# A change to a kernel

A Trainium2 kernel in raw Bass. Each change is traced through the code before it is run; then its result is given, and at the end why.

## The inputs

From the reference program:

~~~python
D_MODEL = 1024
BATCH = 1
SEQ = 256
DEPTH = 2
MEM_LEN = 256
HEAD_DIM = 64
LRU_WIDTH = 256
LRU_BLOCKS = 4
LRU_BLOCK = LRU_WIDTH // LRU_BLOCKS
CONV_WIDTH = 4
LRU_C = 8.0
FOX_HEADS = 8
FOX_WIDTH = FOX_HEADS * HEAD_DIM
RET_HEADS = 4
RET_WIDTH = RET_HEADS * HEAD_DIM
MIX_WIDTH = LRU_WIDTH + FOX_WIDTH + RET_WIDTH
SPLIT_SIZES = (LRU_WIDTH, LRU_WIDTH, FOX_WIDTH, FOX_WIDTH, FOX_WIDTH, FOX_HEADS, RET_WIDTH, RET_WIDTH, RET_WIDTH, RET_WIDTH)
IN_WIDTH = sum(SPLIT_SIZES)
CROSS_HEADS = 4
CROSS_HEAD_DIM = D_MODEL // CROSS_HEADS
D_FF = ((8 * D_MODEL + 3 * 256 - 1) // (3 * 256)) * 256
Q_BLOCK = 128
RET_CHUNK = 128
ROPE_THETA = 10000.0
EPS = 1e-6
DEPTH_2 = 1
D_MIX = D_MODEL
N_HEADS = 8
N_KV_HEADS = 2
D_ATTN = N_HEADS * HEAD_DIM
D_KV = N_KV_HEADS * HEAD_DIM
WINDOW = 128
BLOCK = 128
D_GMLP = D_MIX - D_ATTN
CHUNK = 128
N_GMLP_GROUPS = 8
GMLP_GROUP_DIM = D_GMLP // N_GMLP_GROUPS
D_IN = D_ATTN + 2 * D_KV + 2 * D_GMLP
N_EXPERTS = 16
CAPACITY_FACTOR = 2
def setup_inputs(seed=0):
    out = dict(first_inputs(seed))
    for name, value in second_inputs(seed + 1).items():
        if name != "x":
            out[name + "_2"] = value
    return out
def setup_inputs(seed=0):
    import zlib
    import numpy as np
    out = dict(_drawn_inputs(seed))
    spreads = {}
    factors = {'b_rg': 8.0,
     'b_ig': 8.0,
     'post_ffn_g': 3.208,
     'b_ada_2': 6.329,
     'norm_pre_mix_2': 3.564,
     'norm_post_mix_2': 4.075,
     'sink_2': 64.0,
     'sgu_ln_g_2': 21.609,
     'sgu_ln_b_2': 200.0,
     'b_s_2': 5.673,
     'norm_out_attn_2': 5.071,
     'norm_out_gmlp_2': 5.338,
     'norm_post_ffn_2': 4.462}
    for name, (base, spread) in spreads.items():
        noise = np.random.default_rng([zlib.crc32(name.encode()), seed]).standard_normal(out[name].shape)
        drawn = base * np.exp(spread * noise) if base else spread * noise
        out[name] = __import__('jax').numpy.asarray(drawn.astype(out[name].dtype))
    for name, factor in factors.items():
        out[name] = (out[name] * factor).astype(out[name].dtype)
    return out
~~~

## The kernel

This version passes the check below. Parts that the changes do not touch are left out, as marked.

~~~python
from contextlib import ExitStack
import math
import numpy as np
import concourse.bass as bass
from concourse import mybir
F32 = mybir.dt.float32
I32 = mybir.dt.int32
F32R = mybir.dt.float32r
ALU = mybir.AluOpType
ACT = mybir.ActivationFunctionType
AX = mybir.AxisListType
EPS = 1e-6
# ... lines 13 to 22 left out
for _n, _k in (("mem", 8), ("npm2", 8), ("noa2", 4), ("nog2", 4), ("npf2", 8), ("b_ada", 48), ("b_s", 8),
# ... lines 24 to 46 left out
NW = 4
# ... lines 48 to 67 left out
    def at(self, *name):
        family, n = self.value.get(name, (name[0], 1)) if self.first else self.value[name]
        return self.sem(family), n
# ... lines 71 to 75 left out
class Banks:
# ... lines 77 to 79 left out
    def begin(self):
        self.next, self.held, self.n = 0, {}, [0] * 4
    def take(self, name, hold):
        i = self.next % 4
        while i in self.held.values():
            i = (i + 1) % 4
        self.next = i + 1
# ... lines 87 to 105 left out
FILL = {("mix", 0): (("k", 0), ("k", 1), ("k", 2), ("k", 3)), ("post_mix", 0): (("v", 0), ("v", 1), ("v", 2), ("v", 3)),
        ("post_cross", 0): (("k", 0), ("k", 1)), ("post_ffn", 0): (("k", 2), ("k", 3)),
        ("mix", 1): (("v", 0), ("v", 1), ("v", 2)), ("post_mix", 1): (("v", 3),), ("post_cross", 1): (), ("post_ffn", 1): ()}
class Beside:
    def __init__(self):
        self.lanes = [[], []]
    def add(self, *jobs, lane=0):
        self.lanes[lane].extend(jobs)
    def step(self, n=1):
        for _ in range(n):
            for jobs in self.lanes:
                if jobs:
                    try:
                        next(jobs[0])
                    except StopIteration:
                        jobs.pop(0)
    def finish(self, job):
        while any(job in jobs for jobs in self.lanes):
# ... lines 124 to 132 left out
def memory(nc, ctx):
    M = Memory()
    def sb(name, shape, dt=F32, at=ctx):
        return at.enter_context(nc.sbuf_tensor(name, shape, dt))
    M.PS = ctx.enter_context(nc.psum_tensor("PS", [128, 8, 512], F32))
    C1, N1 = sb("C1", [128, NCONST + 512 + 3584]), sb("N1", [128, 4096])
    M.CST, M.AD = C1[:, 0:NCONST], [C1[:, NCONST + 256 * i:NCONST + 256 + 256 * i] for i in range(2)]
    J1 = C1[:, NCONST + 512:NCONST + 512 + 3584]
    M.ID = M.CST[:, 0:128]
    M.XN, M.GA = (N1[:, 2048 * i:2048 * i + 2048].rearrange("p (a b) -> p a b", a=2) for i in range(2))
    M.PP = [J1[:, 512 * i:512 + 512 * i] for i in range(3)]
    M.PQ = [J1[:, 1536 + 512 * i:2048 + 512 * i] for i in range(2)]
    M.JK = J1[:, 2560:3584]
    M.DG, M.D2, M.D3 = (M.JK[:, 256 * i:256 * i + 256] for i in range(1, 4))
    M.TEMP = [M.D2, M.D3, M.JK[:, 0:256]]
    M.SQ = M.JK[:, 256:768]
    M.PT = sb("PT", [128, PC["n"]])
    M.X = sb("X", [128, 2, 1024])
    M.WR = sb("WR", [128, 8, 16])
    M.T = sb("T", [128, 288])
    M.CSN = sb("CSN", [128, 4, 32])
    M.WF = sb("WF", [128, 8, 8])
    M.ONE = sb("ONE", [128, 8], F32R)
    M.FH, M.FL = (sb(n, [128, 64], F32R)[:, 0:64].rearrange("p (a b) -> p a b", a=8) for n in ("FH", "FL"))
    with ExitStack() as first:
        M.S = sb("S", [128, 10240], F32, first)
        M.BD = sb("BD", [128, 4, 128], F32, first)
        M.MEM = [sb(n, [128, 8, 256], F32R, first) for n in ("MEMh", "MEMl")]
        M.HT = [sb(n, [128, 8, 256], F32R, first) for n in ("HTh", "HTl")]
        M.W = sb("W", [128, 2048 * NW], F32, first)
        M.WH = [sb(f"WH{i}", [128, 2048], F32R, first) for i in range(2)]
        M.WL = [sb(f"WL{i}", [128, 2048], F32R, first) for i in range(2)]
        M.MX = [sb(n, [128, 8, 256], F32R, first) for n in ("MXh", "MXl")]
    M.XS = sb("XS", [128, 8, 512])
    M.XP = [sb(f"XP{i}", [128, 2, 1024], F32R) for i in range(2)]
    M.SEL = sb("SEL", [128, 2, 512], F32R)
    sb("under", [128, 1024])
    WB = sb("WB", [128, BIG * 5])
    M.SLG = sb("SLG", [128, 2, 512])
    M.HF = N1[:, 0:2048].rearrange("p (a b) -> p a b", a=8)
    M.YA = N1[:, 0:2048].rearrange("p (a b) -> p a b", a=2)
    M.W1 = N1[:, 2048:3072].rearrange("p (a b) -> p a b", a=4)
    M.PLACE = [(10240 + BIG * i, 10240 + BIG * i + BIG) for i in range(5)]
    M.PLACE.insert(1, None)
    M.BIG = [WB[:, BIG * i:BIG * i + BIG] for i in range(5)]
# ... lines 178 to 183 left out
    M.GB = view(9216, 1024)
    M.XN1, M.XE = view(7168, 2, 1024), view(2048, 2, 1024)
    M.QT, M.KT, M.V = view(0, 4, 256), view(1024, 4, 256), view(2048, 2, 512)
    M.XC, M.LY = view(3072, 2, 256), view(3584, 2, 256)
    M.A1, M.A2, M.A3, M.A4 = (view(4096 + 512 * i, 2, 256) for i in range(4))
    M.LX = view(5120, 2, 259)
    M.RQ, M.RK, M.RV, M.RG = (view(6144 + 512 * i, 2, 256) for i in range(4))
    M.QR, M.KR, M.S1 = view(8192, 2, 256), view(8704, 2, 256), view(9216, 2, 256)
    M.R1, M.R2 = (v.rearrange("p (t h f) -> p t h f", t=2, h=4) for v in (M.DG, M.D2))
    M.ZF = [v[0:8, :] for v in (M.DG, M.D2, M.D3, M.JK[:, 0:256])]
    M.CN = M.MX[0][0:72, 6, :]
    M.ANG = M.S[:, 9216:9280].rearrange("p (t f) -> p t f", t=2)
    M.TURNS = M.S[:, 9280:9344].rearrange("p (t f) -> p t f", t=2)
    M.REST = M.S[:, 9344:9472].rearrange("p (s t f) -> p s t f", s=2, t=2)
    M.CQ, M.TMP = view(0, 8, 256), view(0, 2, 1024)
    M.CV, M.CK = M.XN, N1[:, 2048:4096].rearrange("p (a b) -> p a b", a=8)
    M.A = [view(512 * i, 2, 256) for i in range(2)]
    M.AW = [view(3072 + 2048 * i, 8, 256) for i in range(2)]
    M.K2, M.V2 = view(1024, 2, 256), view(1536, 2, 128)
    M.VG, M.UG = view(1792, 2, 512), view(2816, 2, 512)
    M.G1, M.G2 = view(3840, 2, 512), view(4864, 2, 512)
    M.WS, M.LN = view(5888, 8, 128), view(6912, 2, 512)
    M.AT, M.GM = view(7936, 2, 512), view(8960, 2, 512)
    M.HD = [view(4096 + 704 * i, 704) for i in range(2)]
    M.HH = [view(5504 + 704 * i, 22, 32) for i in range(2)]
    M.SG = [view(6912 + 256 * i, 256) for i in range(2)]
    M.R4 = two(M.D3)
    M.DN = [view(8192 + 1024 * i, 2, 512) for i in range(2)]
    M.small, at = {}, 0
# ... lines 213 to 217 left out
        M.small[name] = M.T[:, at:at + n]
        at += n
    return M
def tensor_program(e, C):
    up, at, same, M = C.sig.up, C.sig.at, C.sig.same, C.M
    PS, HT, MX, MEM, X, S = M.PS, M.HT, M.MX, M.MEM, M.X, M.S
# ... lines 224 to 241 left out
    def unit(name, l, kind, n, off=0):
        m = C.units.add(name, l, kind, n, off)
        i = m % 2
        e.wait_ge(*at("low", m))
        a = 8 if kind == "cols" else 2
        return m, [x[i][:, :].rearrange("p (a b) -> p a b", a=a) for x in (M.WH, M.WL)]
    def proj_t(name, l, n, src, to, off=0, norm=None):
        m, u = unit(name, l, "cols", n, off)
        ps = two(take(to, hold=True))
        for j in range(2):
            for k in range(8):
                if norm and j == 0 and k % 2 == 0:
                    e.wait_ge(*at("biased_low", k + 1) if norm == ("mix2",) else free("turn", norm, k))
                ins = mm3(ps[:, j, :], part(u, slice(None), k, slice(128 * j, 128 * j + 128)), part(src, slice(None), k),
# ... lines 256 to 261 left out
    def proj_r(name, l, n, src, to, off=0):
        m, u = unit(name, l, "cols", n, off)
        ps = two(take(to, hold=True))
        for j in range(2):
            for k in range(8):
                ins = mm3(ps[:, j, :], part(src, slice(None), k, slice(128 * j, 128 * j + 128)), part(u, slice(None), k),
# ... lines 268 to 273 left out
    def y_unit(name, l, n, src, y, of=None, start=False, last=False):
        m, u = unit(name, l, "rows", n)
        for t in range(2):
            for h in range(2):
                for k in range(2):
                    if start and k == 0 and of:
                        e.wait_ge(*at("yfree", *of, t, h))
                    ins = mm3(PS[:, 2 * t + h, :], part(src, slice(None), k, slice(128 * t, 128 * t + 128)),
                              part(u, slice(None), k, slice(512 * h, 512 * h + 512)), start and k == 0, last and k == 1)
                if last and not (t and h):
                    ins.then_inc(*up("yfull", *y, t, h))
            if t:
                ins.then_inc(*up("unit", m))
            beside.step()
        if last:
            same(("yfull", *y, 1, 1), ("unit", m))
            same(("y", *y), ("unit", m))
        return m
    def out_unit(name, l, n, y, **kw):
        return y_unit(name, l, n, part(MX, slice(None), slice(2 * n, 2 * n + 2)), y, **kw)
    def turning(name, srcs, chunks):
        for k0 in range(0, chunks, 2):
            ps = two(take(("turn", name, k0)))
            for k in range(2):
                for t in range(2):
                    o, i = ps[:, k, 128 * t:128 * t + 128], srcs[t][:, 128 * (k0 + k):128 * (k0 + k) + 128]
# ... lines 300 to 307 stand in the diff
    def pre_norm(name, eighths=False):
        for t in range(2):
            e.wait_ge(*at("scaled_first", name, t))
            for k0 in range(0, 8, 2):
                use = ("turn", name, k0)
                if eighths or k0 == 4:
                    e.wait_ge(*at("scaled_second", name, t))
                if t == 0:
                    take(use, hold=True)
                ps = two(PS[:, 4 + C.banks.uses[use][0], :])
                for k in range(k0, k0 + 2):
                    i = M.XE[:, t, :].rearrange("p (q k) -> p k q", k=8)[:, k, :] if eighths else M.XN1[:, t, 128 * k:128 * k + 128]
                    ins = e.transpose(ps[:, k - k0, 128 * t:128 * t + 128], i, M.ID)
                if t:
                    ins.then_inc(*up("full", *use))
                    drop(use)
    def fill(l, kind, n):
        if kind == "k":
            proj_t("w_ck", l, n, MEM, ("k", l, n))
        else:
            proj_r("w_cv", l, n, MEM, ("v", l, n))
    def norm_after(place, name, layer):
# ... lines 330 to 335 left out
        nrm = norming(name)
        next(nrm)
        for u in units[:-1]:
            fill(layer, *u)
        beside.add(nrm)
        fill(layer, *units[-1])
        beside.finish(nrm)
# ... lines 343 to 356 left out
    def mixer(l):
        def forget():
# ... lines 359 to 361 left out
            for k in range(8):
                ins = mm3(ps[0:8, 0:256], (M.FH[:, k, :], M.FL[:, k, :]), part(HT, slice(None), k), k == 0, k == 7)
# ... lines 364 to 366 left out
            yield
            yield
        def parameters():
            for _ in range(8):
                yield
        def recurrence():
            for _ in range(4):
                yield
            e.wait_ge(*at("bd", l))
            e.wait_ge(*at("conv", l))
            for g in range(2):
                ps = two(take(("gate", l, g)))
                for c in range(2):
                    ins = mm(ps[:, c, :], M.BD[:, 2 * g + c, :], M.XC[:, c, :], True, True)
                ins.then_inc(*up("full", "gate", l, g))
                yield
            for _ in range(6):
                yield
        proj_t("w_in", l, 0, HT, ("lx", l), norm=("mix", l))
# ... lines 386 to 392 stand in the diff
        proj_t("w_in", l, 4, HT, ("kk", l, 0))
        proj_r("w_in", l, 6, HT, ("vv", l, 0))
        beside.finish(fg)
        def scores(h):
            c, po = h // 2, 64 * (h % 2)
            ps = PS[:, 0, :]
            if h:
                e.wait_ge(*at("sc_out", l, h - 1))
            elif l:
                e.wait_ge(*at("yfree", "ffn", l - 1, 0, 0))
            if h % 4 == 0:
                e.wait_ge(*free("q", l, h // 4))
                e.wait_ge(*free("kk", l, h // 4))
            if h == 0:
                e.wait_ge(*at("forget", l))
                e.wait_ge(*at("one_hot"))
            one = M.ONE[0:72, h:h + 1].broadcast_to([72, 128])
            for t in range(2):
                o, nk = ps[:, 0:128] if t == 0 else ps[:, 128:384], 128 * (t + 1)
# ... lines 412 to 414 left out
        def turned(h):
# ... lines 416 to 419 left out
            elif l:
                e.wait_ge(*at("yfree", "ffn", l - 1, 0, 1))
# ... lines 422 to 425 left out
        def values(h):
# ... lines 427 to 430 left out
            elif h % 2 == 0 and l:
                e.wait_ge(*at("yfree", "ffn", l - 1, 1, c))
# ... lines 433 to 469 left out
        proj_t("w_in", l, 3, HT, ("q", l, 1))
        heads(1)
        proj_t("w_in", l, 5, HT, ("kk", l, 1))
        heads(2)
        proj_r("w_in", l, 7, HT, ("vv", l, 1))
        heads(3)
        proj_r("w_in", l, 8, HT, ("rq", l), off=8)
        heads(4)
        proj_r("w_in", l, 9, HT, ("rk", l), off=8)
        heads(5)
        proj_r("w_in", l, 10, HT, ("rv", l), off=8)
        heads(6)
        proj_r("w_in", l, 11, HT, ("rg", l), off=8)
        heads(7)
        if l == 0:
            beside.finish(memory)
            e.wait_ge(*free("turn", ("mem",), 6))
        f0, f1, *late = FILL[("mix", l)]
# ... lines 488 to 490 left out
        for w, src in (("tq", M.RQ), ("tk", M.RK)):
            for _ in turning((w, l), [src[:, 0, :], src[:, 1, :]], 2):
# ... lines 493 to 497 left out
        y = ("mix", l)
# ... lines 499 to 522 left out
    def cross(l):
        def query(n):
            proj_t("w_cq", l, n, HT, ("cq", l, n), norm=("cross", l) if n == 0 else None)
# ... lines 526 to 556 left out
        y = ("cross", l)
        query(0)
        for i in range(6):
# ... lines 560 to 565 left out
            if i >= 4:
                e.wait_ge(*free("co", l, i - 4))
                out_unit("w_co", l, i - 4, y, of=("mix", l), start=i == 4)
# ... lines 569 to 571 left out
                C.units.order.append(("ada", 12 * l + i - 1))
        e.wait_ge(*free("co", l, 2))
        out_unit("w_co", l, 2, y)
        e.wait_ge(*free("co", l, 3))
        out_unit("w_co", l, 3, y, last=True)
    def ffn(l):
        y = ("ffn", l)
        def down(n):
            e.wait_ge(*at("hid", l, n))
            i = n % 4
            m = y_unit("w_down", l, n, part(MX, slice(None), slice(2 * i, 2 * i + 2)), y, of=("cross", l), start=n == 0, last=n == 10)
            same(("down", l, n), ("unit", m))
        for n in range(11):
            proj_t("w_gate", l, n, HT, ("g", l, n), norm=("ffn", l) if n == 0 else None)
            ada_sum(12 * l + n)
            proj_t("w_up", l, n, HT, ("u", l, n))
            if n > 1:
                down(n - 2)
            if n < 10:
                C.units.order.append(("ada", 12 * l + n + 2))
# ... lines 592 to 597 stand in the diff
        norm_after(("post_mix", l), ("cross", l), l)
        cross(l)
        norm_after(("post_cross", l), ("ffn", l), 1)
        ffn(l)
        if l == 0:
            norm_after(("post_ffn", 0), ("mix", 1), 1)
    def second():
        pre_norm(("mix2",))
        for n in range(2):
            proj_t("w_in_2", 0, n, HT, ("q2", n), norm=("mix2",) if n == 0 else None)
        m, u = unit("w_in_2", 0, "cols", 2)
        ps = take(("kv2",))
        for k in range(8):
            mm3(ps[:, 0:256], part(u, slice(None), k, slice(0, 128)), part(HT, slice(None), k), k == 0, k == 7)
        for t in range(2):
            for k in range(8):
                ins = mm3(ps[:, 256 + 128 * t:384 + 128 * t], part(HT, slice(None), k, slice(128 * t, 128 * t + 128)),
                          part(u, slice(None), k, slice(128, 256)), k == 0, k == 7)
        ins.then_inc(*up("unit", m))
# ... lines 617 to 654 left out
        for j, (name, n) in enumerate((("v", 0), ("v", 1), ("u", 0), ("u", 1))):
            proj_r("w_in_2", 0, (5, 6, 3, 4)[j], HT, (name + "g", n))
# ... lines 657 to 668 left out
        for _ in turning(("gm",), [M.GM[:, 0, :], M.GM[:, 1, :]], 4):
# ... lines 670 to 673 left out
        out_unit("w_out_2", 0, 2, y, of=("ffn", 1), start=True)
        e.wait_ge(*at("scaled", ("at",), 0))
        for _ in turning(("at",), [M.AT[:, 0, :], M.AT[:, 1, :]], 4):
# ... lines 677 to 794 left out
def scalar_program(e, C):
    up, at, M, K = C.sig.up, C.sig.at, C.M, C.M.small
    PS, HT, MX, MEM, X = M.PS, M.HT, M.MX, M.MEM, M.X
# ... lines 798 to 802 left out
    def par(name, i=0, n=1):
        a = PC[name][0] + i
        return M.PT[:, a:a + n]
    def high(m):
        e.wait_ge(*at(f"w{m % NW}", m))
        if m >= 2:
            e.wait_ge(*at("unit", m - 2))
        e.activation(M.WH[m % 2][:, :], M.W[:, 2048 * (m % NW):2048 * (m % NW) + 2048], ACT.Copy).then_inc(*up("high", m))
        done.add(m)
    def ahead():
# ... lines 813 to 815 left out
    def early():
        m = here + 1
        if m < len(units) and m not in done:
            high(m)
    def unit(between=None, *args):
        nonlocal here
        ahead()
        here += 1
        if between:
            between(*args)
        beside.step(2)
    def full(*use):
        e.wait_ge(*at("full", *use))
        i, _ = C.banks.uses[use]
        return PS[:, 4 + i, :]
    def squares(name, src, ready):
        for t in range(2):
            for h in range(2):
                e.wait_ge(*at(*ready, t, h))
                e.activation(M.XN1[:, t, 512 * h:512 * h + 512], src[:, t, 512 * h:512 * h + 512], ACT.Square, scale=1.0 / 32,
                             accum_out=K["ss4"][:, 2 * t + h:2 * t + h + 1]).then_inc(*up("sq", name, t, h))
    def scaled(name, src=X, dst=M.XN1):
        for t in range(2):
            e.wait_ge(*at("rstd", name, t))
            e.activation(dst[:, t, 512:1024], src[:, t, 512:1024], ACT.Copy, scale=K["rs"][:, t:t + 1]).then_inc(
                *up("scaled_second", name, t))
    def turning(name, dst, first, chunks, gain):
        for k0 in range(0, chunks, 2):
            ps = two(full("turn", name, k0))
            for k in (k0, k0 + 1):
# ... lines 846 to 855 stand in the diff
            pass
    def post_squares(y, src=None):
        for t in range(2):
            for h in range(2):
                e.wait_ge(*at("yfull", *y, t, h))
                if t or h:
                    e.wait_ge(*at("ysq", *y, *((t, 0) if h else (0, 1))))
                i = PS[:, 2 * t + h, :] if src is None else src[:, t, 512 * h:512 * h + 512]
                e.activation(M.SQ, i, ACT.Square, scale=1.0 / 32, accum_out=K["ss4"][:, 2 * t + h:2 * t + h + 1]).then_inc(
                    *up("ysq", *y, t, h))
    def fill_out(l, kind, n):
        if kind == "k":
            e.activation(M.CK[:, 2 * n:2 * n + 2, :], two(full("k", l, n)), ACT.Copy).then_inc(*freed("k", l, n))
        else:
            e.activation(M.CV[:, :, 256 * n:256 * n + 256], two(full("v", l, n)), ACT.Copy).then_inc(*freed("v", l, n))
    def norm_after(place, nrm, layer):
        units = FILL[place]
        if len(units) < 2:
            early()
            next(nrm)
# ... lines 876 to 878 left out
            run_all(nrm)
            return
        unit()
        next(nrm)
# ... lines 883 to 886 left out
        beside.add(nrm)
        unit()
        fill_out(layer, *units[-1])
        beside.finish(nrm)
    def parameters():
        e.wait_ge(*at("par"))
        for l in range(2):
            e.activation(K["sp2"][:, 2 * l:2 * l + 2], par(f"lam{l}", 0, 2), ACT.Abs).then_inc(*step("act_step"))
# ... lines 895 to 901 left out
        e.activation(K["cs"], par("c", 0, 8), ACT.Tanh, scale=0.5).then_inc(*up("c_tanh"))
# ... lines 903 to 909 left out
    def mixer(l):
# ... lines 911 to 948 left out
            yield
            yield
            e.wait_ge(*at("a_sq", l))
            e.activation(flat(M.A3), flat(M.A3), ACT.Sqrt).then_inc(*up("a_root", l))
            yield
            yield
            yield
            yield
            e.wait_ge(*at("lru_out", l))
            e.activation(MX[0][:, 0:2, :], M.A2, ACT.Copy).then_inc(*up("lru_high", l))
        def q_out(n):
            e.activation(M.QT[:, 2 * n:2 * n + 2, :], two(full("q", l, n)), ACT.Copy, scale=0.125).then_inc(*freed("q", l, n))
        def k_out(n):
            e.activation(M.KT[:, 2 * n:2 * n + 2, :], two(full("kk", l, n)), ACT.Copy).then_inc(*freed("kk", l, n))
        def v_out(n):
            e.activation(M.V[:, :, 256 * n:256 * n + 256], two(full("vv", l, n)), ACT.Copy).then_inc(*freed("vv", l, n))
        unit()
        unit()
        e.activation(M.LY, two(full("ly", l)), ACT.Copy).then_inc(*freed("ly", l))
# ... lines 968 to 974 stand in the diff
        unit()
        k_out(0)
        unit()
        v_out(0)
        beside.finish(fg)
        def scores(h):
            P = M.PP[(12 * l + h) % 3]
            e.wait_ge(*at("nmx", l, h))
            for t in range(2):
                o, c = (P[:, 0:128], P[:, 128:384])[t], 2 * h + t
                ins = e.activation(o, o, ACT.Exp, bias=K["nmx"][:, c:c + 1], accum_out=K["sms"][:, c:c + 1])
            ins.then_inc(*up("exp", l, h))
        def turned(h):
            e.wait_ge(*at("pt", l, h))
            if h >= 2:
                e.wait_ge(*at("pv", l, h - 2))
            e.activation(M.PQ[h % 2][:, 0:384], PS[:, 1, 0:384], ACT.Copy).then_inc(*up("pt_out", l, h))
            if h == 7:
                C.sig.same(("yfree", "heads", l, 0, 1), ("pt_out", l, h))
# ... lines 994 to 1025 left out
        e.activation(M.S1, ps, ACT.Tanh, scale=0.5).then_inc(*up("rg_tanh", l))
        f0, f1, *late = FILL[("mix", l)]
        if l == 0:
            beside.finish(memory)
# ... lines 1030 to 1039 left out
        next(last)
# ... lines 1041 to 1047 left out
    def cross(l):
# ... lines 1049 to 1067 left out
        def values(h):
            ps = two(full("co", l, h))
            if h == 0:
                e.wait_ge(*at("y", "mix", l))
# ... lines 1072 to 1086 left out
    def ffn(l):
        for n in range(11):
            A, i = M.A[n % 2], n % 4
            unit()
            unit()
            g = two(full("g", l, n))
            if n >= 2:
                e.wait_ge(*at("hid", l, n - 2))
            e.activation(flat(A), flat(g), ACT.Tanh, scale=0.5).then_inc(*up("f_tanh", l, n))
            if n > 1:
                unit()
            e.wait_ge(*free("u", l, n))
            if n < 4:
                e.wait_ge(*at("y", "cross", l))
            else:
                e.wait_ge(*at("down", l, n - 4))
            e.activation(MX[0][:, 2 * i:2 * i + 2, :], A, ACT.Copy).then_inc(*up("f_hi", l, n))
        unit()
        unit()
    e.wait_ge(*at("set"))
    e.activation(K["warm"], K["zero"], ACT.Square).then_inc(*step("act_step"))
    squares(("mix", 0), X, ("x",))
# ... lines 1109 to 1117 stand in the diff
        norm_after(("post_mix", l), norming(("cross", l), par(f"pre_cross{l}", 0, 8), ("x", "mix", l)), l)
        cross(l)
        post_squares(("cross", l))
        norm_after(("post_cross", l), norming(("ffn", l), par(f"pre_ffn{l}", 0, 8), ("x", "cross", l)), 1)
        ffn(l)
        post_squares(("ffn", l))
        if l == 0:
            norm_after(("post_ffn", 0), norming(("mix", 1), par("pre_mix1", 0, 8), ("x", "ffn", 0)), 1)
    early()
    def second():
        nonlocal here
        squares(("mix2",), X, ("x", "ffn", 1))
        scaled(("mix2",))
        for k0 in range(0, 8, 2):
            for k in (k0, k0 + 1):
                e.wait_ge(*free("turn", ("mix2",), k0))
                e.activation(HT[0][:, k, :], M.TEMP[k % 3], ACT.Copy).then_inc(*up("hi", ("mix2",), k))
        for n in range(2):
            unit()
            e.activation(M.QT[:, 2 * n:2 * n + 2, :], two(full("q2", n)), ACT.Copy, scale=0.125).then_inc(*freed("q2", n))
        ahead()
# ... lines 1139 to 1163 left out
        for name, dst in (("v", M.VG), ("u", M.UG)):
            for n in range(2):
# ... lines 1166 to 1168 left out
                y = dst[:, :, 256 * n:256 * n + 256]
# ... lines 1170 to 1178 left out
        e.activation(M.XN[:, 0, 0:512], M.GM[:, 0, :], ACT.Square, accum_out=K["ss4"][:, 0:1]).then_inc(*up("gm_sq"))
        beside.finish(heads)
        run_all(turning(("gm",), MX, 4, 4, par("nog2", 0, 4)))
        e.wait_ge(*free("o2", 7))
        e.activation(M.XN[:, 0, 0:512], M.AT[:, 0, :], ACT.Square, accum_out=K["ss4"][:, 0:1]).then_inc(*up("at_sq"))
        unit()
        run_all(turning(("at",), MX, 0, 4, par("noa2", 0, 4)))
# ... lines 1186 to 1190 left out
    squares(("exp",), X, ("x", "mix2"))
    scaled(("exp",), X, M.XE)
# ... lines 1193 to 1225 left out
def vector_program(e, C):
    up, at, M, K = C.sig.up, C.sig.at, C.M, C.M.small
    PS, HT, MX, MEM, X = M.PS, M.HT, M.MX, M.MEM, M.X
# ... lines 1229 to 1233 left out
    def par(name, i=0, n=1):
        a = PC[name][0] + i
        return M.PT[:, a:a + n]
# ... lines 1237 to 1244 left out
    def low(m):
        i = m % 2
        e.wait_ge(*at("high", m))
        e.tensor_tensor(M.WL[i][:, :], M.W[:, 2048 * (m % NW):2048 * (m % NW) + 2048], M.WH[i][:, :].bitcast(F32),
                        ALU.subtract).then_inc(*up("low", m))
        done.add(m)
    def ahead():
        for m in range(here, min(here + 2, len(units))):
            if m not in done:
                low(m)
    def unit(between=None, *args):
        nonlocal here
        ahead()
        here += 1
        if between:
            between(*args)
        beside.step(2)
    def full(*use):
        e.wait_ge(*at("full", *use))
        i, _ = C.banks.uses[use]
        return PS[:, 4 + i, :]
    def mean_square(name, ready, t, out):
        e.wait_ge(*ready)
        stt(K["ms"][:, t:t + 1], K["ss4"][:, 2 * t:2 * t + 1], EPS, K["ss4"][:, 2 * t + 1:2 * t + 2], ALU.add, ALU.add).then_inc(
            *up(out, *name, t))
    def norm_head(name, src=X, dst=M.XN1):
        for t in range(2):
            mean_square((name,), at("sq", name, t, 1), t, "ms")
            e.wait_ge(*at("rstd", name, t))
            ts(dst[:, t, 0:512], src[:, t, 0:512], K["rs"][:, t:t + 1], None, ALU.mult).then_inc(*up("scaled_first", name, t))
    def turning(name, dst, first, chunks, gain):
        for k0 in range(0, chunks, 2):
            ps = two(full("turn", name, k0))
            e.wait_ge(*at("hi", name, k0 + 1))
            for k in (k0, k0 + 1):
                g = 1.0 if gain is None else gain[:, k:k + 1]
# ... lines 1281 to 1295 stand in the diff
                else:
                    e.wait_ge(*at("ysq", *y, t, 0))
                c = slice(512 * h, 512 * h + 512)
                i = PS[:, 2 * t + h, :] if src is None else src[:, t, c]
                g = gain[:, c]
                e.tensor_tensor(tmp[:, t, c], i, g, ALU.mult).then_inc(*up("yfree", *y, t, h))
            e.wait_ge(*at("prs", *y, t))
            for h in range(2):
                c = slice(512 * h, 512 * h + 512)
                e.wait_ge(*at("yfree", *y, t, h))
                stt(X[:, t, c], tmp[:, t, c], K["rs2"][:, t:t + 1], X[:, t, c], ALU.mult, ALU.add).then_inc(*up("x", *y, t, h))
    def modulation(i):
        acc, w = M.AD[i % 2], M.AW[i % 2]
        e.wait_ge(*at(f"aw{i % 2}", i))
        if i > 1:
            e.wait_ge(*at("ada_sum", ADA[i - 2]))
        if i == 0:
            e.wait_ge(*at("cs"))
        ts(acc, w[:, 0, :], K["cs"][:, 0:1], None, ALU.mult).then_inc(*step())
        for k in range(1, 8):
            if k % 2 == 0:
                yield
            own()
            stt(acc, w[:, k, :], K["cs"][:, k:k + 1], acc, ALU.mult, ALU.add).then_inc(*(up("ada_acc", ADA[i]) if k == 7 else step()))
        yield
    def ada_sum(i):
        n = ADA[i]
        e.wait_ge(*at("ada_sum", n))
        i, _ = C.banks.uses[("ada", n)]
# ... lines 1325 to 1330 left out
        if sec < 2:
            s = 8 * sec + 2 * j
            o, b, i = K["MT"][:, s:s + 2], par("b_ada", s, 2), ps[:, 0:2]
        else:
            o, b, i = (v[32 * j:32 * j + 32] for v in (K["MT"][:, 8 * sec - 8:8 * sec], par("b_ada", 8 * sec, 8), ps[:, 0:8]))
        stt(o, i, 1.0 if sec in (1, 4) else 0.0, b, ALU.add, ALU.add).then_inc(*freed("ada", n))
    def norm_after(place, nrm):
        units = FILL[place]
        if len(units) < 2:
            next(nrm)
            for _ in units:
                unit()
            run_all(nrm)
            return
        unit()
        next(nrm)
        for _ in units[1:-1]:
            unit()
        beside.add(nrm)
        unit()
        beside.finish(nrm)
    def parameters():
        e.wait_ge(*at("par"))
        for l in range(2):
            ts(K["sp1"][:, 2 * l:2 * l + 2], par(f"lam{l}", 0, 2), -1.0, 0.0, ALU.mult, ALU.max)
# ... lines 1356 to 1370 left out
        for l in range(2):
            ts(K["hb"][:, 4 * l:4 * l + 2], par(f"b_rg{l}", 0, 2), 0.5, None, ALU.mult)
            ins = ts(K["hb"][:, 4 * l + 2:4 * l + 4], par(f"b_ig{l}", 0, 2), 0.5, None, ALU.mult)
# ... lines 1374 to 1376 left out
        stt(K["cs"], K["cs"], 1.0, par("c", 0, 8), ALU.add, ALU.mult).then_inc(*step())
# ... lines 1378 to 1415 left out
    def mixer(l):
        ZF = M.ZF
        def forget():
# ... lines 1419 to 1423 left out
            else:
                e.wait_ge(*at("y", "ffn", 0))
# ... lines 1426 to 1447 left out
        def recurrence():
            e.wait_ge(*free("lx", l))
            for c in range(2):
                o = M.XC[:, c, :]
                w = [par(f"conv_w{l}", 2 * j + c) for j in range(4)]
                ts(o, M.LX[:, c, 3:259], w[3], par(f"conv_b{l}", c), ALU.mult, ALU.add).then_inc(*step())
# ... lines 1454 to 1480 left out
            own()
            stt(flat(M.A3), flat(M.A3), 1.0, flat(M.A2), ALU.add, ALU.mult).then_inc(*up("a_sq", l))
            yield
            e.wait_ge(*at("a_root", l))
            stt(flat(M.A4), flat(M.A4), 0.5, flat(M.A3), ALU.mult, ALU.mult).then_inc(*step())
            yield
            own()
            for c in range(2):
                e.tensor_tensor_scan(M.A2[:, c, :], M.A1[:, c, :], M.A4[:, c, :], 0.0, ALU.mult, ALU.add).then_inc(*step())
                yield
            own()
            stt(flat(M.A2), flat(M.A2), 0.5, flat(M.LY), ALU.mult, ALU.mult).then_inc(*up("lru_out", l))
            e.wait_ge(*at("lru_high", l))
            e.tensor_tensor(MX[1][:, 0:2, :], M.A2, MX[0][:, 0:2, :].bitcast(F32), ALU.subtract).then_inc(*up("lru", l))
        unit()
        ps = two(full("lx", l))
        e.memset(M.LX[:, :, 0:3], 0.0)
        e.tensor_copy(M.LX[:, :, 3:259], ps).then_inc(*freed("lx", l))
        unit()
# ... lines 1500 to 1506 stand in the diff
        beside.finish(fg)
        def maxima(h):
            P, col = M.PP[(12 * l + h) % 3], 2 * h
            ps = PS[:, 0, :]
            e.wait_ge(*at("scores", l, h))
            if h >= 3:
                e.wait_ge(*at("pt", l, h - 3))
            for t, (a, b, m) in enumerate(((0, 128, C_MASK + 128), (128, 384, C_MASK))):
                ins = e.tensor_tensor_reduce(P[:, a:b], ps[:, a:b], M.CST[:, m:m + b - a if t else m + 128], 1.0, NEG, ALU.add, ALU.max,
                                             K["mxx"][:, col + t:col + t + 1])
            ins.then_inc(*up("sc_out", l, h))
            if h == 7:
                same(("yfree", "heads", l, 0, 0), ("sc_out", l, h))
            e.wait_ge(*at("sc_out", l, h))
            ts(K["nmx"][:, col:col + 2], K["mxx"][:, col:col + 2], -1.0, None, ALU.mult).then_inc(*up("nmx", l, h))
        def probabilities(h):
            P, col = M.PP[(12 * l + h) % 3], 2 * h
            e.wait_ge(*at("exp", l, h))
            e.reciprocal(K["rcp"][:, col:col + 2], K["sms"][:, col:col + 2]).then_inc(*step())
# ... lines 1526 to 1555 left out
        def retained():
            i, _ = C.banks.uses[("ry", l)]
# ... lines 1558 to 1561 left out
            e.tensor_reduce(K["s80"], y8, AX.X, ALU.add).then_inc(*step())
# ... lines 1563 to 1567 left out
            e.tensor_reduce(K["s82"], groups(M.A4), AX.X, ALU.add).then_inc(*step())
# ... lines 1569 to 1576 left out
            for _ in range(6):
# ... lines 1578 to 1584 left out
        if l == 0:
            beside.finish(memory)
        heads(7)
        for w, dst in (("tq", M.QR), ("tk", M.KR)):
            ps = two(full("turn", (w, l), 0))
            for k in range(2):
                ins = ts(dst[:, k, :], ps[:, k, :], 1.0, 0.0, ALU.mult, ALU.add)
# ... lines 1592 to 1601 left out
        next(last)
        beside.add(last)
        unit()
        for _ in FILL[("mix", l)][2:]:
            unit()
        beside.finish(last)
        unit()
    def cross(l):
        def scores(h):
            P, col = M.PP[h % 3], 2 * h
            ps = two(full("cs", l, h))
            e.tensor_reduce(K["mxx"][:, col:col + 2], ps, AX.X, ALU.max).then_inc(*step())
            own()
            ts(K["nmx"][:, col:col + 2], K["mxx"][:, col:col + 2], -1.0, None, ALU.mult).then_inc(*up("cnmx", l, h))
            e.wait_ge(*free("cs", l, h))
            e.reciprocal(K["rcp"][:, col:col + 2], K["sms"][:, col:col + 2]).then_inc(*step())
            own()
            for t in range(2):
                o = P[:, 256 * t:256 * t + 256]
                ins = ts(o, o, K["rcp"][:, col + t:col + t + 1], None, ALU.mult)
            ins.then_inc(*up("cprobs", l, h))
        def values(h):
            ps = two(full("co", l, h))
            e.wait_ge(*at("co_high", l, h))
# ... lines 1626 to 1638 stand in the diff
                unit()
            if i >= 2:
                values(i - 2)
        unit()
        unit()
# ... lines 1644 to 1650 stand in the diff
            unit()
            next(job)
            g, u = flat(two(full("g", l, n))), flat(two(full("u", l, n)))
            e.wait_ge(*at("f_tanh", l, n))
            stt(flat(A), flat(A), 1.0, g, ALU.add, ALU.mult).then_inc(*freed("g", l, n))
            next(job)
            if n > 1:
                unit()
            next(job)
            e.wait_ge(*free("g", l, n))
            stt(flat(A), flat(A), 0.5, u, ALU.mult, ALU.mult).then_inc(*freed("u", l, n))
            e.wait_ge(*at("f_hi", l, n))
            e.tensor_tensor(MX[1][:, 2 * i:2 * i + 2, :], A, MX[0][:, 2 * i:2 * i + 2, :].bitcast(F32), ALU.subtract).then_inc(
                *up("hid", l, n))
# ... lines 1665 to 1691 stand in the diff
        nonlocal here
        e.wait_ge(*free("ada", 23))
        e.tensor_tensor(K["gs"][:, 0:8], par("npm2", 0, 8), K["MT"][:, 8:16], ALU.mult)
        e.tensor_tensor(K["gs"][:, 8:16], par("npf2", 0, 8), K["MT"][:, 24:32], ALU.mult).then_inc(*up("gs"))
        norm_head(("mix2",))
        e.wait_ge(*at("gs"))
        for k0 in range(0, 8, 2):
            ps = two(full("turn", ("mix2",), k0))
            for k in (k0, k0 + 1):
                if k >= 3:
                    e.wait_ge(*at("biased_low", k - 3))
                ins = ts(M.TEMP[k % 3], ps[:, k - k0, :], K["gs"][:, k:k + 1], K["MT"][:, k:k + 1], ALU.mult, ALU.add)
            ins.then_inc(*freed("turn", ("mix2",), k0))
            for k in (k0, k0 + 1):
                e.wait_ge(*at("hi", ("mix2",), k))
                e.tensor_tensor(HT[1][:, k, :], M.TEMP[k % 3], HT[0][:, k, :].bitcast(F32), ALU.subtract).then_inc(*up("biased_low", k))
        e.wait_ge(*at("gb", "mix2"))
        e.tensor_tensor(M.GA[:, 0, :], M.GA[:, 0, :], M.GB, ALU.mult).then_inc(*up("ga_mix"))
        unit()
        unit()
        ahead()
# ... lines 1713 to 1718 left out
        def scores(h):
# ... lines 1720 to 1725 left out
            e.tensor_reduce(K["mxx"][:, col:col + 2], two(P), AX.X, ALU.max).then_inc(*step())
# ... lines 1727 to 1746 left out
        for name, dst in (("v", M.VG), ("u", M.UG)):
            for n in range(2):
# ... lines 1749 to 1751 left out
                y = dst[:, :, 256 * n:256 * n + 256]
# ... lines 1753 to 1776 left out
        for t in range(2):
            ps = full("sgu", t)
            o = M.GM[:, t, :]
            e.tensor_tensor(o.rearrange("p (g c) -> p g c", g=8), ps.rearrange("p (g c) -> p g c", g=8),
                            par("b_s", 0, 8).unsqueeze(2).broadcast_to([128, 8, 64]), ALU.add).then_inc(*freed("sgu", t))
# ... lines 1782 to 1784 left out
        def half_head(name, src, square, rs):
            e.tensor_tensor_reduce(M.XN[:, 1, 0:512], src[:, 1, :], src[:, 1, :], 1.0, 0.0, ALU.mult, ALU.add,
# ... lines 1787 to 1791 left out
            for t in (1, 0):
                e.wait_ge(*at("rstd", name, t))
                ts(src[:, t, :], src[:, t, :], rs[:, t:t + 1], None, ALU.mult).then_inc(*up("scaled", name, t))
# ... lines 1795 to 1797 left out
        run_all(turning(("gm",), MX, 4, 4, par("nog2", 0, 4)))
# ... lines 1799 to 1801 left out
        run_all(turning(("at",), MX, 0, 4, par("noa2", 0, 4)))
# ... lines 1803 to 1806 left out
        post_norm(("mix2",), M.GA[:, 0, :])
    second()
    norm_head(("exp",), X, M.XE)
# ... lines 1810 to 1819 left out
    e.tensor_reduce(K["amx"], lg, AX.X, ALU.max).then_inc(*step())
# ... lines 1821 to 1831 left out
    for _ in range(4):
# ... lines 1833 to 1853 left out
    e.tensor_tensor(M.GA[:, 1, :], M.GA[:, 1, :], M.GB, ALU.mult).then_inc(*up("ga_moe"))
    for k in range(1, 8, 2):
        ts(M.XS[:, k, :], full("xs", k), K["gs"][:, 8 + k:9 + k], K["MT"][:, 16 + k:17 + k], ALU.mult, ALU.add).then_inc(*freed("xs", k))
    for ex in range(16):
# ... lines 1858 to 1869 left out
        for hf in range(2):
# ... lines 1871 to 1873 left out
            for t in range(2):
                o = M.YA[:, t, 512 * hf:512 * hf + 512]
                e.wait_ge(*at("full", "scat", ex, hf, t))
                if ex < 15:
                    i, _ = C.banks.uses[("scat", ex, hf, t)]
# ... lines 1879 to 1889 left out
    post_norm(("moe",), M.GA[:, 1, :], M.YA, M.YA)
def gpsimd_program(e, C):
    up, at, M, K, D = C.sig.up, C.sig.at, C.M, C.M.small, C.D
# ... lines 1893 to 1903 left out
    def gain(row, *to):
        e.dma_start(M.GB, row.broadcast_to([128, 1024])).then_inc(*up("gb", *to, by=16))
# ... lines 1906 to 1909 left out
    for l in range(2):
        rstd(("mix", l))
        e.wait_ge(*free("turn", ("mix", l), 6))
# ... lines 1913 to 1919 left out
        if l == 0:
            e.dma_start(M.WR[:, :, :], D["w_router_2"][0].rearrange("(p k) n -> p k n", k=8)).then_inc(*up("wr", by=16))
            rstd(("mem",))
# ... lines 1923 to 1939 left out
        gain(D["post_mix_g"][l:l + 1, :], "mix", l)
        post_rstd(("mix", l))
        rstd(("cross", l))
        e.wait_ge(*at("x", "mix", l, 1, 1))
        gain(D["post_cross_g"][l:l + 1, :], "cross", l)
        post_rstd(("cross", l))
        rstd(("ffn", l))
        e.wait_ge(*at("x", "cross", l, 1, 1))
        gain(D["post_ffn_g"][l:l + 1, :], "ffn", l)
        if l:
            e.wait_ge(*at("y", "cross", 1))
# ... lines 1951 to 1953 left out
        post_rstd(("ffn", l))
    e.wait_ge(*at("x", "ffn", 1, 1, 1))
    gain(D["norm_post_mix_2"][0:1, :], "mix2")
# ... lines 1957 to 1975 left out
    gain(D["norm_post_ffn_2"][0:1, :], "moe")
# ... lines 1977 to 1985 left out
def sync_program(e, C, out):
    up, at, same, M, K, D = C.sig.up, C.sig.at, C.sig.same, C.M, C.M.small, C.D
    units = C.units.all
    def load_unit(m):
        name, l, kind, n, off = units[m]
        w, a = D[name][l], 8
        src = w[:, 256 * n + off:256 * n + off + 256] if kind == "cols" else w[256 * n:256 * n + 256, :]
        if kind == "rows":
            a = 2
        if m >= NW:
            e.wait_ge(*at("low", m - NW))
        e.dma_start(M.W[:, 2048 * (m % NW):2048 * (m % NW) + 2048].rearrange("p (a b) -> p a b", a=a),
                    src.rearrange("(k p) n -> p k n", p=128)).then_inc(*up(f"w{m % NW}", m, by=16))
    def load_modulation(i):
        e.wait_ge(*(at("ada_acc", ADA[i - 2]) if i % 12 > 1 else at("y", "mix", i // 12)))
        n = ADA[i]
        e.dma_start(M.AW[i % 2], D["w_ada_2"][0][:, 256 * n:256 * n + 256].rearrange("(k p) n -> p k n", p=128)).then_inc(
            *up(f"aw{i % 2}", i, by=16))
    for t in range(2):
        e.dma_start(M.X[:, t, :], D["x"][0, 128 * t:128 * t + 128, :]).then_inc(*up(f"x{t}", by=16))
# ... lines 2006 to 2017 stand in the diff
        for h in range(2):
            same(("mem", t, h), (f"mem{t}",))
    for what, i in C.units.order[NW - 1:]:
        if what == "unit":
            load_unit(i)
        else:
            load_modulation(i)
    n = len(units)
    nbuf = len(M.BIG)
    c = 0
    def buffer():
        nonlocal c
        i = c % nbuf
        if c >= nbuf:
            e.wait_ge(*at("chunk", c - nbuf))
        elif M.PLACE[i] is None:
            e.wait_ge(*C.free("o2", 7))
        else:
            lo, hi = M.PLACE[i]
            e.wait_ge(*at("full", "v", 1, 3))
            e.wait_ge(*at("full", "ug", 1))
            for m in range(n - NW, n):
                if 18944 + 2048 * (m % NW) < hi and 18944 + 2048 * (m % NW + 1) > lo:
                    e.wait_ge(*at("low", m))
# ... lines 2042 to 2051 left out
    for t in range(2):
        for h in range(2):
            e.wait_ge(*at("x", "moe", t, h))
        e.dma_start(out[0, 128 * t:128 * t + 128, :], M.X[:, t, :]).then_inc(*up("out", t, by=16))
    e.wait_ge(*at("out", 1))
class Shared:
    def __init__(self, M, D, sig):
        self.M, self.D, self.sig = M, D, sig
# ... lines 2060 to 2064 left out
    def freed(self, *use):
        i, _ = self.banks.uses[use]
        return self.sig.sem(f"bank{i}"), 1
def program(nc, D, out):
    with ExitStack() as ctx:
        C = Shared(memory(nc, ctx), D, Signals(nc, ctx))
# ... lines 2071 to 2079 left out
        def _(e):
            tensor_program(e, C)
        @block.scalar
        def _(e):
            scalar_program(e, C)
        @block.vector
        def _(e):
            vector_program(e, C)
        @block.gpsimd
        def _(e):
            gpsimd_program(e, C)
        @block.sync
        def _(e):
            sync_program(e, C, out)
_DIRECT = ["x", "mem", "post_mix_g", "w_in", "w_rg", "w_ig", "w_out", "post_cross_g", "w_cq",
# ... lines 2095 to 2097 left out
def layout(inputs):
    g = {k: np.ascontiguousarray(inputs[k]) for k in _DIRECT}
    def rows(a):
# ... lines 2101 to 2104 left out
    for l in range(2):
        parts += [rows(inputs[n][l]) for n in ("pre_mix_g", "pre_cross_g", "pre_ffn_g", "conv_w", "conv_b", "b_rg", "b_ig",
                                               "lru_lambda")]
    parts += [rows(inputs["mem_norm_g"]), rows(inputs["norm_pre_mix_2"]), rows(inputs["norm_out_attn_2"]),
              rows(inputs["norm_out_gmlp_2"]), eighths(inputs["norm_pre_ffn_2"])]
    for s in range(6):
        parts.append((eighths if s in (3, 4) else rows)(np.asarray(inputs["b_ada_2"])[0, 1024 * s:1024 * s + 1024]))
    parts += [
              rows(inputs["b_s_2"]), rows(inputs["c_2"])]
# ... lines 2114 to 2131 left out
~~~

## The check

Each version is built for the chip and then run in the instruction-level simulator with its race detector on. The run must end, and the outputs must be finite and agree with the reference within bounds. A version can fail by a data race, a semaphore race, a deadlock, NaN or inf, wrong values, a read of memory that it has not written, or a refusal by the build. The simulator fills memory that was never written with NaN and refuses most reads of bytes that still belong to an earlier tile.

## Change 1, to the kernel above

~~~diff
--- before.py
+++ after.py
@@ -300,8 +300,9 @@
                     ins = e.transpose(o, i, M.ID)
             ins.then_inc(*up("full", "turn", name, k0))
             yield
-    def norming(name, rows=M.XN1):
-        yield
+    def norming(name, rows=M.XN1, pad=0):
+        for _ in range(1 + pad):
+            yield
         e.wait_ge(*at("scaled_first", name, 1))
         e.wait_ge(*at("scaled_second", name, 1))
         yield from turning(name, [rows[:, 0, :], rows[:, 1, :]], 8)
@@ -386,7 +387,7 @@
         proj_t("w_in", l, 1, HT, ("ly", l))
         fg, rec = forget(), recurrence()
         beside.add(fg, rec)
-        memory = norming(("mem",), M.XN)
+        memory = norming(("mem",), M.XN, 2)
         if l == 0:
             beside.add(parameters(), memory, lane=1)
         proj_t("w_in", l, 2, HT, ("q", l, 0))
@@ -592,6 +593,7 @@
         down(9)
         ada_sum(12 * l + 11)
         down(10)
+    e.wait_ge(*at("id"))
     pre_norm(("mix", 0))
     for l in range(2):
         mixer(l)
@@ -846,10 +848,12 @@
                 g = 1.0 if gain is None else gain[:, k:k + 1]
                 e.activation(dst[0][:, first + k, :], ps[:, k - k0, :], ACT.Identity, scale=g).then_inc(*up("hi", name, k))
             yield
-    def norming(name, gain, ready, src=X, dst=HT, rows=M.XN1):
+    def norming(name, gain, ready, src=X, dst=HT, rows=M.XN1, pad=0):
         squares(name, src, ready)
         yield
         scaled(name, src, rows)
+        for _ in range(pad):
+            yield
         yield from turning(name, dst, 0, 8, gain)
     def run_all(job):
         for _ in job:
@@ -968,7 +972,7 @@
         fg, rec = forget(), recurrence()
         beside.add(fg, rec)
         if l == 0:
-            memory = norming(("mem",), par("mem", 0, 8), ("mem",), M.XN, MEM, M.XN)
+            memory = norming(("mem",), par("mem", 0, 8), ("mem",), M.XN, MEM, M.XN, 2)
             beside.add(parameters(), memory, lane=1)
         unit()
         q_out(0)
@@ -1109,9 +1113,9 @@
     scaled(("mix", 0))
     high(0)
     here = 0
-    early()
     e.wait_ge(*at("par"))
     run_all(turning(("mix", 0), HT, 0, 8, par("pre_mix0", 0, 8)))
+    early()
     for l in range(2):
         mixer(l)
         post_squares(("mix", l))
@@ -1281,15 +1285,18 @@
                 ins = stt(dst[1][:, first + k, :], ps[:, k - k0, :], g, dst[0][:, first + k, :].bitcast(F32), ALU.mult, ALU.subtract)
             ins.then_inc(*freed("turn", name, k0))
             yield
-    def norming(name, gain, dst=HT, *rows):
+    def norming(name, gain, dst=HT, *rows, pad=0):
         norm_head(name, *rows)
-        yield
+        for _ in range(1 + pad):
+            yield
         yield from turning(name, dst, 0, 8, gain)
     def run_all(job):
         for _ in job:
             pass
-    def post_norm(y, gain, src=None, tmp=M.TMP):
+    def post_norm(y, gain, src=None, tmp=M.TMP, between=None):
         for t in range(2):
+            if t and between:
+                between()
             for h in range(2):
                 if h:
                     mean_square(y, at("ysq", *y, t, 1), t, "pms")
@@ -1500,7 +1507,7 @@
         fg, rec = forget(), recurrence()
         beside.add(fg, rec)
         if l == 0:
-            memory = norming(("mem",), par("mem", 0, 8), MEM, M.XN, M.XN)
+            memory = norming(("mem",), par("mem", 0, 8), MEM, M.XN, M.XN, pad=2)
             beside.add(parameters(), memory, lane=1)
         for _ in range(3):
             unit()
@@ -1626,13 +1633,13 @@
             e.tensor_tensor(MX[1][:, 2 * h:2 * h + 2, :], ps, MX[0][:, 2 * h:2 * h + 2, :].bitcast(F32), ALU.subtract).then_inc(
                 *freed("co", l, h))
         unit()
-        job = modulation(12 * l)
+        jobs = [modulation(12 * l + i) for i in range(2)]
         for i in range(6):
             if i < 4:
                 scores(i)
-            else:
-                next(job)
-                next(job)
+            if i >= 2:
+                for _ in range(2):
+                    next(jobs[i // 2 - 1])
             if i + 1 < 4:
                 unit()
             if i >= 4:
@@ -1644,7 +1651,7 @@
     def ffn(l):
         for n in range(11):
             A, i = M.A[n % 2], n % 4
-            job = modulation(12 * l + n + 1)
+            job = modulation(12 * l + n + 1) if n else iter(range(4))
             unit()
             next(job)
             ada_sum(12 * l + n)
@@ -1665,27 +1672,27 @@
         unit()
         ada_sum(12 * l + 11)
         unit()
+    nrm = norming(("mix", 0), par("pre_mix0", 0, 8))
+    next(nrm)
+    low(0)
     e.wait_ge(*at("id"))
     for i in range(2):
         ins = e.tensor_copy(M.ONE[64 * i:64 * i + 64, :], M.ID[0:64, 0:8])
     ins.then_inc(*up("one_hot"))
-    nrm = norming(("mix", 0), par("pre_mix0", 0, 8))
-    next(nrm)
-    low(0)
     e.wait_ge(*at("par"))
     run_all(nrm)
     for l in range(2):
         mixer(l)
         e.wait_ge(*at("gb", "mix", l))
-        post_norm(("mix", l), M.GB)
+        post_norm(("mix", l), M.GB, between=None if l else ahead)
         norm_after(("post_mix", l), norming(("cross", l), par(f"pre_cross{l}", 0, 8)))
         cross(l)
         e.wait_ge(*at("gb", "cross", l))
-        post_norm(("cross", l), M.GB)
+        post_norm(("cross", l), M.GB, between=None if l else ahead)
         norm_after(("post_cross", l), norming(("ffn", l), par(f"pre_ffn{l}", 0, 8)))
         ffn(l)
         e.wait_ge(*at("gb", "ffn", l))
-        post_norm(("ffn", l), M.GB)
+        post_norm(("ffn", l), M.GB, between=None if l else ahead)
         if l == 0:
             norm_after(("post_ffn", 0), norming(("mix", 1), par("pre_mix1", 0, 8)))
     def second():
@@ -2006,12 +2013,14 @@
         for h in range(2):
             same(("x", t, h), (f"x{t}",))
     e.dma_start(M.CST[:, 0:128], D["consts"][:, 0:128]).then_inc(*up("id", by=16))
+    load_unit(0)
     e.dma_start(M.PT[:, :], D["params"]).then_inc(*up("par", by=16))
-    for m in range(NW - 1):
-        load_unit(m)
     e.dma_start(K["posf"].bitcast(I32), D["positions_t"]).then_inc(*up("sm", 0, by=16))
     e.dma_start(K["bf"][0:8, :], D["fox_b_t"]).then_inc(*up("sm", 1, by=16))
     e.dma_start(K["snk"], D["sink_2"].broadcast_to([128, 8])).then_inc(*up("sm", by=16))
+    e.wait_ge(*at("w0", 0))
+    for m in range(1, NW - 1):
+        load_unit(m)
     e.dma_start(M.CST[:, 128:NCONST], D["consts"][:, 128:NCONST]).then_inc(*up("cst", by=16))
     for t in range(2):
         e.dma_start(M.XN[:, t, :], D["mem"][0, 128 * t:128 * t + 128, :]).then_inc(*up(f"mem{t}", by=16))
~~~

### Trace

1. The diff, in its order.
- Tensor `norming` gains `pad`: 1+pad empty steps before its transposes. Memory norm gets 2.
- Tensor waits for `id` before the first `pre_norm`.
- Scalar `norming` gains `pad` empty steps between `scaled` and `turning`; memory gets 2.
- Scalar `early()` moves behind the first `turning`.
- Vector `norming` gains `pad`; `post_norm` gains `between`, called before t=1.
- Vector `cross` runs modulations 12l and 12l+1 over i=2..5; `ffn` uses a dummy iterator at n=0. Touches AD[0..1], AW[0..1], `aw0`, `aw1`, `ada_acc`.
- Vector start: `norm_head` and `low(0)` go before the `id` wait and the ONE copies.
- `post_norm` of the three layer-0 norms passes `ahead`.
- Sync: unit 0 loads before params; units 1 and 2 load after a wait on `w0`, behind three small loads.

2. Do the padded generators stay aligned across engines? Tensor: resumes 1, 2, 3 are empty, resume 4 does turn 0, then 5, 6, 7 do turns 2, 4, 6, and 8 stops. Scalar: resume 1 `squares`, 2 `scaled` and the first pad yield, 3 the second pad yield, 4 turn 0. Vector: resume 1 `norm_head`, with yields at 1, 2, 3; resume 4 turn 0. All three agree. The shift is two steps, which is one unit, since Scalar and Vector call `beside.step(2)` per unit, so the position inside a unit keeps its parity.

3. Is there room before the finish? Lane 1 holds `parameters` then memory. Tensor's `parameters` yields 8 times and stops at step 9. Memory then has steps 10 to 16, with turns at 13, 14, 15, 16, and stops at 17. Ten units follow the `beside.add` (w_in 2,4,6,3,5,7,8,9,10,11), so at least 20 steps. `beside.finish(memory)` would drain any rest. The yields of the other two `parameters` bodies are partly left out, but they are unchanged.

4. Could the shifted turns jam the four banks? A sample, ignoring other takers: kk1=0, vv1=1, rq=2, t0=3, t2=0, rk=1, t4=2, t6=3. t4 needs rq freed. Its consumer follows the steps of unit rq, and t4 is consumed in unit rk's steps, later on the consumers too. t6 needs t0 freed, which comes earlier still. No cycle there. The gate takes interleave as well and are not in this sample.

5. Does the later memory norm meet other data? `squares` still writes XN1 (S 7168..9216) at step 10, well before RV (7168) is filled in the rv unit, and `scaled` still runs at step 11. Only transposes of XN and writes to MEM move. MEM is first read by Tensor in `fill`, after `beside.finish(memory)` and `free("turn", ("mem",), 6)`. CK lies in N1[2048:4096], away from XN at 0..2048. Closed.

6. Who orders M.ID for the first transposes? Before, Vector waited for `id` ahead of `norm_head`, so `scaled_first` carried that order. Now `norm_head` comes first and the inheritance is gone. The added `e.wait_ge(*at("id"))` stands directly before `pre_norm(("mix", 0))`, and every later transpose is behind it on the same sequencer. ONE is read in `scores` after `at("one_hot")`, still incremented by the second copy. The first copy is followed by another on the same in-order queue, as before.

7. Start-up cycle check. Vector: `norm_head` waits for `sq` and `rstd`, which Scalar and GpSimd supply without the moved items. `low(0)` waits for `high(0)`, which Scalar issues after `scaled`; that waits for `w0`, loaded right after `id`. Scalar next waits for `par`, then `turning` waits for Tensor's `full`, needing `scaled_first` and `id`. All are available. Vector's turn waits for `hi` and frees banks. Then `early()` does `high(1)`, waiting for `w1`. Sync issues that after `w0` reaches its first 16, which needs no engine. Vector's first `unit()` asks for `low(1)`, behind `high(1)`. No circle. `done` keeps `high(1)` from being issued twice.

8. Semaphores of the sync change: unit 0 still makes the first increment of `w0`, and unit 4 is its next, held by `low(0)`. The wait has one possible source. `sm` keeps its three increments in order. `C.units.order[NW - 1:]` still starts at entry 3, with units 0, 1 and 2 loaded by hand.

9. Modulation counts. The generator yields before k=2, 4, 6 and at the end: four resumes finish it. In `cross`, i=2 and 3 give `jobs[0]` 2+2 resumes, i=4 and 5 give `jobs[1]` 2+2 (indices 0,0,1,1). Both reach `ada_acc`. In `ffn`, n=0 makes four `next(job)` calls on `iter(range(4))`: exactly enough, no StopIteration. n=1 runs 12l+2, n=10 runs 12l+11. The sequence 0..11 is complete and in the same order, so the `ada_acc` counts keep their meaning.

10. Does Vector at i=2 wait for a load stuck behind its own later work? AW loads 0 and 1 wait for `y mix`, already past. Tensor appends `("ada", 12 * l + i - 1)`; since `ffn` continues at 12l+2, that is i=1 and 2. The guard is left out. Let q be the first query unit. Load ada 0 stands behind loads up to about q+2, which needs `low(q-2)`; Vector has issued `low` to q+3 by i=2. Load ada 1 stands behind q+3, needing `low(q-1)`. Both clear.

11. Are AD and AW safe? For i=12, `acc` is AD[0] and waits for `ada_sum` of ADA[10]; for i=13 it is AD[1], waiting for ADA[11]. Tensor issues both in layer-0 `ffn`. For i=0, `cs` is waited; i=1 follows it on Vector. The next load into AW0 is ada 2, waiting for `ada_acc` of ADA[0]. AW0 (3072..5120) and AW1 (5120..7168) were already filled at this time, and CQ/TMP end at 2048. `own()` on each resume covers the accumulator's previous step, even with `scores` steps between.

12. `ahead` inside `post_norm`. At that point `low(here)` is done, so `low(here+1)` is new and waits for `high(here+1)`. Could Scalar need x from t=1 first? Scalar's `post_squares` needs `yfull` and its own `ysq` only. For layer 0 the FILL lists have 4, 2 and 2 units, so `norm_after` takes `unit()` before `next(nrm)`, the squares that read x. That `ahead` body (lines 813 to 815) is left out; `early` with `here + 1` and the mirrored Vector form fit it issuing `here+1`. `high(here+1)` waits for unit here-1, the finished last output unit, and for a load needing `low(here-3)`. No wait reaches back to t=1.

13. Is WL overwritten too early? `low(here+1)` reuses the half of unit here-1, and `high` already waited for that unit. Layer 1, where the lists are shorter, passes None.

14. Weighing: no fault emerges. The riskiest new access is the early `low(here+1)` in `post_norm`; its data is closed by `e.wait_ge(*at("unit", m - 2))` in `high`, and its progress by Scalar's `unit()` ahead of `next(nrm)`. The first transposes are closed by Tensor's new `id` wait. What remains is bank order. The forecast is a pass.

Verdict before the run: it passes the check (chance of passing: 88 in 100).

### Result

The version passed the check. It also gave the right result on a Trainium2 chip.

## Why change 1 passed

A near version failed with a data race:

~~~text
RaceCondition: Single-core race (core 0)
READ(C1) without proper synchronization with prior op WRITE(C1) that updates s_id to 16, but this READ only waited on s_id >= 0. The prior op is SDMA packets on HWDGE queue of SP (qSPDynamicHW) engines 0,1,2,3,4,5,6,7,8,9,10,11,12,13,14,15 (#2 on engine 0).
Prior Instruction I-14867 :  SP DMACopy out=[dt.float32@C1_set:[[6720, 128], [1, 128]]] in=[dt.float32@in_consts_set:[[2624, 128], [1, 128]]] queue=qSPDynamicHW mode=Copy oob_is_err=True cce_op=AluOpType.bypass single_packet=False ant_dge_precooked=True  update:S[s_id]+=16
[cut]
~~~

From that version to this one:

~~~diff
--- before.py
+++ after.py
@@ -594,4 +594,5 @@
         ada_sum(12 * l + 11)
         down(10)
+    e.wait_ge(*at("id"))
     pre_norm(("mix", 0))
     for l in range(2):
~~~

Vector's start-up order changed. `norm_head` and `low(0)` now run before Vector's `e.wait_ge(*at("id"))`. `pre_norm(("mix", 0))` reads `M.ID`, a slice of C1, in `e.transpose(..., M.ID)`. It waits for `scaled_first` and `scaled_second`, and neither now implies that the identity has landed. Before the change, `scaled_first` came after Vector's `id` wait and carried that order to Tensor.

The added Tensor line `e.wait_ge(*at("id"))`, directly before `pre_norm`, restores the order for every later transpose on that queue. The near version differs only by lacking it. Its message reports a READ of C1 that waited only on `s_id >= 0`, against the SP DMA that raises `s_id` to 16 and writes 128 columns of C1. The cut message does not print the reader; it is likely the first Tensor transpose.

The deciding rule is in the DMA skill page: only the full increment of 16 means that all the data has landed. The message's `s_id >= 0` shows that no other wait on the path supplied it. The chip's right result is for this version; no chip run of the near version is shown.

The trace in hindsight. The forecast was right. Step 6 decided it: it found that the `id` order once inherited through `scaled_first` was gone and named the new Tensor wait that closes it. The counts hold on recount: turn 0 at resume 4 on all three engines, four resumes per modulation, four `next(job)` calls in `ffn`. Step 4 rested on a sample of takes, with the gate takes left out. Step 10 left the guard on the appended `ada` loads open, and step 12 inferred Scalar's `ahead` body. The pass settles the bank-order doubt of step 14 and those guesses as far as the simulator's run goes.

To carry over. When a wait is moved later on one engine, list the other engines that inherited its order through a semaphore raised after it, and check that each reader of the DMA's bytes now waits for the full 16 itself or through another chain.
